# A change to a kernel

A Trainium2 kernel in Tile for eight cores. Each change is traced through the code before it is run; then its result is given, and at the end why.

## The inputs

From the reference program:

~~~python
D_MODEL = 1024
BATCH = 1
SEQ = 512
DEPTH = 1
N_MEM = 256
D_MIX = D_MODEL
D_HGRN = D_MIX // 2
D_POOL = D_MIX - D_HGRN
HGRN_HEADS = 4
HGRN_HEAD_DIM = D_HGRN // HGRN_HEADS
CHUNK = 64
POOL_WINDOWS = (2, 4, 8, 16)
POOL_GROUPS = len(POOL_WINDOWS)
POOL_GROUP_DIM = D_POOL // POOL_GROUPS
D_IN_PROJ = 4 * D_HGRN + D_POOL
D_FF = ((8 * D_MODEL // 3 + 255) // 256) * 256
XA_HEADS = 4
XA_HEAD_DIM = D_MODEL // XA_HEADS
ALPHA = (2.0 * DEPTH) ** 0.25
BETA = (8.0 * DEPTH) ** -0.25
LN_EPS = 1e-5
RMS_EPS = 1e-6
kernel_name = "hymba_hgrn2_pool_macaron_deepnorm"
_drawn_inputs = setup_float32
def setup_float32(seed: int = 0) -> dict:
    key = jax.random.key(0)
    ks = jax.random.split(key, 26)
    L = DEPTH
    nrm = lambda k, shape, scale: jax.random.normal(k, shape, jnp.float32) * scale
    return {
        "x": nrm(ks[0], (BATCH, SEQ, D_MODEL), 1.0),
        "mem": nrm(ks[1], (BATCH, N_MEM, D_MODEL), 1.0),
        "w_ffn1_in": nrm(ks[2], (L, D_MODEL, 2 * D_FF), D_MODEL ** -0.5),
        "w_ffn1_out": nrm(ks[3], (L, D_FF, D_MODEL), BETA * D_FF ** -0.5),
        "ln1_g": 1.0 + nrm(ks[4], (L, D_MODEL), 0.02),
        "ln1_b": nrm(ks[5], (L, D_MODEL), 0.02),
        "w_mix_in": nrm(ks[6], (L, D_MODEL, D_IN_PROJ), D_MODEL ** -0.5),
        "hgrn_lb": nrm(ks[7], (L + 1, D_HGRN), 0.5),
        "hgrn_gnorm": 1.0 + nrm(ks[8], (L, HGRN_HEAD_DIM), 0.02),
        "pool_w": nrm(ks[9], (L, POOL_GROUPS, POOL_GROUP_DIM, POOL_GROUP_DIM), POOL_GROUP_DIM ** -0.5),
        "pool_scale": 1.0 + nrm(ks[10], (L, D_POOL), 0.1),
        "w_mix_out": nrm(ks[11], (L, D_MIX, D_MODEL), BETA * D_MIX ** -0.5),
        "ln2_g": 1.0 + nrm(ks[12], (L, D_MODEL), 0.02),
        "ln2_b": nrm(ks[13], (L, D_MODEL), 0.02),
        "xa_wq": nrm(ks[14], (L, D_MODEL, D_MODEL), D_MODEL ** -0.5),
        "xa_wk": nrm(ks[15], (L, D_MODEL, D_MODEL), D_MODEL ** -0.5),
        "xa_wv": nrm(ks[16], (L, D_MODEL, D_MODEL), BETA * D_MODEL ** -0.5),
        "xa_wo": nrm(ks[17], (L, D_MODEL, D_MODEL), BETA * D_MODEL ** -0.5),
        "ln3_g": 1.0 + nrm(ks[18], (L, D_MODEL), 0.02),
        "ln3_b": nrm(ks[19], (L, D_MODEL), 0.02),
        "w_ffn2_in": nrm(ks[20], (L, D_MODEL, 2 * D_FF), D_MODEL ** -0.5),
        "w_ffn2_out": nrm(ks[21], (L, D_FF, D_MODEL), BETA * D_FF ** -0.5),
        "ln4_g": 1.0 + nrm(ks[22], (L, D_MODEL), 0.02),
        "ln4_b": nrm(ks[23], (L, D_MODEL), 0.02),
    }
def setup_float32(seed=0):
    import zlib
    import numpy as np
    out = dict(_drawn_inputs(seed))
    spreads = {}
    factors = {'ln1_g': 2.789,
     'hgrn_lb': 5.199,
     'hgrn_gnorm': 22.901,
     'ln2_g': 2.862,
     'ln2_b': 2.712,
     'ln3_g': 2.884,
     'ln3_b': 2.806,
     'ln4_g': 7.951,
     'ln4_b': 8.21,
     'pool_scale': 3.48}
    for name, (base, spread) in spreads.items():
        noise = np.random.default_rng([zlib.crc32(name.encode()), seed]).standard_normal(out[name].shape)
        drawn = base * np.exp(spread * noise) if base else spread * noise
        out[name] = __import__('jax').numpy.asarray(drawn.astype(out[name].dtype))
    for name, factor in factors.items():
        out[name] = (out[name] * factor).astype(out[name].dtype)
    return out
def setup_inputs():
    return {k: jnp.asarray(v).astype(jnp.bfloat16) for k, v in setup_float32(0).items()}
~~~

## The kernel

This version passes the check below. Parts that the changes do not touch are left out, as marked.

~~~python
import numpy as np
import ml_dtypes
import concourse.bass as bass
from concourse import mybir
F32 = mybir.dt.float32
BF = mybir.dt.bfloat16
ACT = mybir.ActivationFunctionType
ALU = mybir.AluOpType
AX = mybir.AxisListType
G8 = [list(range(8))]
ALPHA = 2.0 ** 0.25
KT = [(0, 128), (128, 128), (256, 96)]
SMALL = [8, 4, 2, 1]
ROWS = 80
def input_shard_spec():
    c = ("core_a", "core_b", "hbm")
    h = ("core_a", "core_b")
    return {
        "w_ffn1_out": (None, c, None),
        "w_ffn2_out": (None, c, None),
        "hgrn_lb": (None, h),
        "pool_scale": (None, h),
        "pool_w": (None, h, None, None),
        "xa_wk": (None, None, h),
        "xa_wv": (None, None, h),
    }
def _level(n, m):
    s = np.arange(n)[:, None]
    t = np.arange(n)[None, :]
    tb = t % (2 * m)
    base = t - tb
    ref = base + m - 1
    fwd = (tb >= m) & (s > ref) & (s <= t)
    bwd = (tb < m) & (s > t) & (s <= ref)
    return (fwd | bwd).astype(np.float32)
def bc(ap, dim, n):
    shape = list(ap.shape)
    shape[dim] = n
    return ap.broadcast_to(shape)
# ... lines 40 to 63 left out
        def band(tile, off):
            tt = np.arange(128)[None, :] + 128 * tile
            ss = np.arange(128)[:, None] + 128 * (tile + off)
            b = ((tt - ss >= 0) & (tt - ss < w) & (ss >= 0)) / np.minimum(tt + 1, w)
            if off == 0:
                b = b - (tt == ss)
            return b.astype(np.float32)
# ... lines 71 to 75 left out
def kernel(tc, ins, outs):
# ... lines 77 to 80 left out
    NCONST = const_np.shape[1]
    ET = mybir.EngineType
# ... lines 83 to 87 left out
    ):
        def bank(shape=(128, 512), dt=F32):
            return ps.tile(list(shape), dt, tag="bank", name="bank")
        def mm(out, l, r, start, stop):
            return nc.tensor.matmul(out, l, r, start=start, stop=stop)
        def hold(later, earlier):
            tc.add_manual_dep(later.ins, earlier.ins.name,
                              mybir.DependencyInfo(mybir.DependencyClass.Sync, mybir.DependencyReason.DATA),
                              reason="keep the queue free for the exchanges")
        wz = sb.tile([128, 512], BF, name="wz")
# ... lines 98 to 101 left out
        scratch = ps1.tile([128, 512], F32, name="scratch")
        def warm(cols):
            while cols > 0:
                n = min(cols, 512)
                mm(scratch[:, 0:n], wz[:, 0:128], wz[:, 0:n], True, True)
                cols -= n
        load = nc.sync.dma_start
        const = sb.tile([128, NCONST], BF, name="const")
        nc.gpsimd.dma_start(out=const[:, 0:128], in_=const_d[:, 0:128])
        xbuf = sb.tile([128, 8, 1024], BF, name="xbuf", tag="xbuf")
        x_sb = [xbuf[:, t, :] for t in range(4)]
        xT = xbuf[:, 4:8, :].rearrange("p a b -> p (a b)").rearrange("p (k t) -> p k t", k=8)
        def load_x(t):
            load(out=x_sb[t], in_=ins["x"][0, 128 * t : 128 * t + 128, :])
        W = {}
        def alloc_w(i):
            W[i] = (sb.tile([128, 8, 352], BF, name=f"wg{i}", tag="wg"), sb.tile([128, 8, 352], BF, name=f"wu{i}", tag="wu"),
                    sb.tile([128, 3, 1024], BF, name=f"wo{i}", tag="wo"))
        alloc_w(1)
        def load_gu(i, k, n):
            wv = ins[f"w_ffn{i}_in"][0].rearrange("(k p) c -> p k c", p=128)
            return [load(out=W[i][q][:, k : k + n, :], in_=wv[:, k : k + n, bass.ds(pid_s * 352 + 2816 * q, 352)])
                    for q in range(2)]
        def load_wo(i):
            wo = ins[f"w_ffn{i}_out"]
            return [load(out=W[i][2][:, 0:2, :], in_=wo[0, 0:256, :].rearrange("(k p) c -> p k c", p=128)),
                    load(out=W[i][2][0:96, 2, :], in_=wo[0, 256:352, :])]
        load_x(0)
# ... lines 130 to 139 left out
        vec = sb.tile([ROWS, 128], BF, name="vec")
        for n, name in enumerate(["ln1_g", "ln1_b", "ln2_g", "ln2_b", "ln3_g", "ln3_b", "ln4_g", "ln4_b"]):
            nc.gpsimd.dma_start(out=vec[8 * n : 8 * n + 8, :], in_=ins[name][0].rearrange("(a b) -> a b", b=128))
        nc.gpsimd.dma_start(out=vec[66:67, :], in_=ins["hgrn_gnorm"][:, :])
        nc.gpsimd.dma_start(out=vec[67:68, :], in_=ins["pool_scale"][:, :])
        nc.gpsimd.dma_start(out=vec[64:66, :], in_=ins["hgrn_lb"][:, :])
        lbb = sb.tile([128, 2, 128], BF, name="lbb")
        for j in range(2):
            nc.gpsimd.dma_start(out=lbb[:, j, :], in_=bc(ins["hgrn_lb"][j : j + 1, :], 0, 128))
        wmix = sb.tile([128, 8, 8, 128], BF, name="wmix", tag="wmix")
        mv = ins["w_mix_in"][0].rearrange("(k p) c -> p k c", p=128)
        def load_mix(n):
            b = [1, 2, 4, 0, 3][n]
            return load(out=wmix[:, :, n, :], in_=mv[:, :, bass.ds((pid_s // 2) * 128 + b * 512, 128)])
        wk = sb.tile([128, 8, 256], BF, name="wk")
        wv_ = sb.tile([128, 8, 256], BF, name="wv")
        def load_xa(w, n):
            return load(out=w[:], in_=ins[n][0].rearrange("(k p) c -> p k c", p=128))
        mem_sb = sb.tile([128, 1024], BF, name="mem_sb")
        per = sb.tile([128, 640], BF, name="per")
        poolw = sb.tile([128, 128], BF, name="poolw")
        wmo = sb.tile([128, 2, 1024], BF, name="wmo")
        def cst(i, n=1):
            return const[:, i * 128 : (i + n) * 128]
        ident, ones, mean_m, hmean_m, prefix, suffix = (cst(i) for i in range(6))
        masks = const[:, 13 * 128 : 13 * 128 + 160]
        blk = const[:, 13 * 128 + 160 : 13 * 128 + 288]
        rows_m = const[:, 13 * 128 + 288 : 13 * 128 + 416]
        eps5 = sb.tile([128, 2], F32, name="eps5")
        nc.gpsimd.memset(eps5[:, 0:1], 1e-5)
        nc.gpsimd.memset(eps5[:, 1:2], 1e-6)
        nc.scalar.preload_act_table_set("silu_and_others")
        def transpose_x(ts):
            for k in (0, 4):
                for t in ts:
                    pt = bank((128, 4, 128), BF)
                    for i in range(4):
                        nc.tensor.transpose(pt[:, i, :], x_sb[t][:, (k + i) * 128 : (k + i + 1) * 128], ident)
                    copy = nc.vector.tensor_copy if t % 2 == 0 else nc.scalar.copy
                    copy(xT[:, k : k + 4, t * 128 : (t + 1) * 128], pt[:])
        cols = sb.tile([128, ROWS], F32, name="cols")
        FW = {(1, 0): 32, (1, 1): 32, (2, 0): 16, (2, 1): 16, (4, 0): 32, (4, 1): 16, (4, 2): 16}
        MB = {key_: 4 for key_ in FW}
        zrecv = {}
        for key_, w in MB.items():
            F = FW[key_]
            dims = [128, 8, F, w] if key_[0] == 4 else [128, 8, w, F]
            zrecv[key_] = [sb.tile(dims, BF, name=f"zr{key_[0]}_{key_[1]}_{j}") for j in range(8 // w)]
        hg1 = sb.tile([128, 2, 8, 256], BF, name="hg1")
        hg3 = [sb.tile([128, 8, 128], BF, name=f"hg3_{j}") for j in range(4)]
        kv = sb.tile([128, 8, 512], BF, name="kv")
        og = [sb.tile([4 * FW[(4, j)], 8, 256], BF, name=f"og{j}") for j in range(3)]
        shared = [t[:] for z in zrecv.values() for t in z] + [hg1[:]] + [t[:] for t in hg3] + [kv[:]]
        shared += [t[:] for t in og]
        NS = sum(len(z) for z in zrecv.values()) + 4 + 1 + 4 + 3
        with tc.collective(replica_groups=G8, shared_outs=shared, sems=NS) as cc:
            sem = iter(cc.sems)
            def exchange(dst, src, **kw):
                s = next(sem)
                inc = cc.remote_dma_broadcast_einops(dst, src, remote_sem=s, **kw)
                cc.wait_inc(s, inc, acquire=[dst])
            def scatter(key_, j, cuts):
                w = MB[key_]
                F = FW[key_]
                x_first = key_[0] == 4
                snd = sb.tile([128, 8, w, F], BF, name=f"zs{key_[0]}_{key_[1]}_{j}", tag=f"zs{w}_{F}_{j}" + ("b" if key_ == (2, 1) else ""))
                r = None
                snd = snd[:]
                if x_first:
                    snd = snd.rearrange("p s w f -> p s (w f)").rearrange("p s (f w) -> p s f w", w=w)
                for src, m0 in cuts:
                    m = src.shape[1]
                    dst = snd[:, :, :, m0 : m0 + m] if x_first else snd[:, :, m0 : m0 + m, :]
                    if x_first:
                        dst = (dst.rearrange("p s (a u) m -> p m s a u", a=2) if F == 32 else
                               dst.rearrange("p s u m -> p m s u"))
                    elif len(src.shape) == 5:
                        dst = dst.rearrange("p s m (a u) -> p m s a u", a=2)
                    else:
                        dst = dst.rearrange("p s m u -> p m s u")
                    if j == 0 if key_ == (4, 2) else m0 % 2 if m == 1 else m0 == 2 and key_[0] == 2:
                        r = nc.vector.tensor_copy(dst, src)
                    else:
                        r = nc.scalar.copy(dst, src)
                exchange(zrecv[key_][j][:], snd, rearrange="R p S m f -> S p R m f")
                return r
            def newton(y, v, t):
                I32 = mybir.dt.int32
                nc.vector.tensor_scalar(out=t.bitcast(I32), in0=v.bitcast(I32), scalar1=1, scalar2=None,
                                        op0=ALU.logical_shift_right)
                nc.vector.tensor_scalar(out=y.bitcast(I32), in0=t.bitcast(I32), scalar1=-1.0,
                                        scalar2=float(0x5F3759DF), op0=ALU.mult, op1=ALU.add)
                for _ in range(2):
                    nc.vector.tensor_tensor(t, y, y, ALU.mult)
                    nc.vector.scalar_tensor_tensor(out=t, in0=t, scalar=-0.5, in1=v, op0=ALU.mult, op1=ALU.mult)
                    nc.vector.scalar_tensor_tensor(out=y, in0=t, scalar=1.5, in1=y, op0=ALU.add, op1=ALU.mult)
            def reduce_ln(n, c, resid, scale, ah=None, on_act=True):
                pair = n == 2
                F = 32 if pair else FW[(n, c)]
                zr, w = zrecv[(n, c)], MB[(n, c)]
                zz = sb.tile([128, 8, 2, F], BF, name=f"zz{n}{c}", tag=f"zz{c}")
                for j in range(8 // w):
                    acc = bank((128, w, F))
                    ms = slice(w * j, w * j + w)
                    for hf in range(2 if pair else 1):
                        rs = list(range(hf, 8, 2)) if pair else list(range(8))
                        dst = acc[:, :, 16 * hf : 16 * hf + 16] if pair else acc[:]
                        for i, r in enumerate(rs):
                            mm(dst, ident, zr[j][:, r, :, :], i == 0, i == len(rs) - 1)
                    zo, ai, ri = zz[:, ms, 0, :], acc[:], resid[:, ms]
                    if len(resid.shape) == 4:
                        zo, ai = (t.rearrange("p k (a u) -> p k a u", a=2) for t in (zo, ai))
                    nc.vector.scalar_tensor_tensor(out=zo, in0=ai, scalar=scale, in1=ri, op0=ALU.mult, op1=ALU.add)
                    nc.scalar.square(zz[:, ms, 1, :], zz[:, ms, 0, :])
                    if j < 8 // w - 1:
                        yield
                yield
                s4 = sb.tile([128, 4, F], F32, name=f"s4_{n}{c}", tag=f"s4{c}")
                zc = sb.tile([128, 8, F], F32, name=f"zc{n}{c}", tag=f"zc{c}")
                hn = hn2[:, :, 32 * c : 32 * c + 32] if pair else sb.tile([128, 8, F], BF, name=f"hn{n}{c}", tag=f"hn{c}")
                g = bc(cols[:, 16 * (n - 1) : 16 * (n - 1) + 8].unsqueeze(2), 2, F)
                b = bc(cols[:, 16 * (n - 1) + 8 : 16 * n].unsqueeze(2), 2, F)
                if pair:
                    cs = slice(32 * c, 32 * c + 32)
                    sm = bank((128, F))
                    for k in range(8):
                        mm(sm[:], mean_m, zz[:, k, 0, :], k == 0, k == 7)
                    nc.vector.tensor_tensor(zc[:], zz[:, :, 0, :], bc(sm[:].unsqueeze(1), 1, 8), ALU.subtract)
                    nc.vector.tensor_tensor(zg2[:, :, cs], zc[:], g, ALU.mult)
                    nc.scalar.square(s4[:, 0, :], sm[:])
                    yield
                    sm = bank((128, F))
                    for k in range(8):
                        mm(sm[:], mean_m, zz[:, k, 1, :], k == 0, k == 7)
                    yield
                    nc.vector.tensor_tensor(s4[:, 1, :], sm[:], s4[:, 0, :], ALU.subtract)
                    nc.vector.tensor_scalar(out=s4[:, 1, :], in0=s4[:, 1, :], scalar1=0.0, scalar2=None, op0=ALU.max)
                    nc.scalar.activation(s4[:, 2, :], s4[:, 1, :], ACT.Ln, bias=eps5[:, 0:1])
                    nc.scalar.activation(y2[:, cs], s4[:, 2, :], ACT.Exp, scale=-0.5)
                    yield
                    nc.gpsimd.tensor_tensor(zc[:], zc[:], g, ALU.mult)
                    nc.gpsimd.tensor_tensor(zc[:], zc[:], bc(y2[:, cs].unsqueeze(1), 1, 8), ALU.mult)
                    nc.gpsimd.tensor_tensor(hn, zc[:], b, ALU.add)
                    yield
                    return
                sm = bank((128, F))
                st = bank((128, 2, F))
                for k in range(8):
                    mm(sm[:], mean_m, zz[:, k, 0, :], k == 0, k == 7)
                for k in range(8):
                    mm(st[:].rearrange("p a u -> p (a u)"), mean_m, zz[:, k].rearrange("p a u -> p (a u)"),
                       k == 0, k == 7)
                nc.scalar.square(s4[:, 0, :], st[:, 0, :])
                nc.vector.tensor_tensor(zc[:], zz[:, :, 0, :], bc(sm[:].unsqueeze(1), 1, 8), ALU.subtract)
                nc.vector.tensor_tensor(s4[:, 1, :], st[:, 1, :], s4[:, 0, :], ALU.subtract)
                y = s4[:, 2, :]
                if on_act:
                    nc.vector.tensor_scalar(out=s4[:, 1, :], in0=s4[:, 1, :], scalar1=0.0, scalar2=None, op0=ALU.max)
                    nc.scalar.activation(y, s4[:, 1, :], ACT.Ln, bias=eps5[:, 0:1])
                    nc.scalar.activation(y, y, ACT.Exp, scale=-0.5)
                else:
                    nc.vector.tensor_scalar(out=s4[:, 1, :], in0=s4[:, 1, :], scalar1=0.0, scalar2=1e-5,
                                            op0=ALU.max, op1=ALU.add)
                    newton(y, s4[:, 1, :], s4[:, 3, :])
                nc.vector.tensor_tensor(zc[:], zc[:], g, ALU.mult)
                if pair:
                    yield
                yield
                np_ = 2 if n == 1 else 1
                for p in range(np_):
                    kw = 8 // np_
                    sl = slice(kw * p, kw * p + kw)
                    nc.vector.tensor_tensor(zc[:, sl, :], zc[:, sl, :], bc(y.unsqueeze(1), 1, kw), ALU.mult)
                    nc.vector.tensor_tensor(hn[:, sl, :], zc[:, sl, :], b[:, sl, :], ALU.add)
                    if n == 1:
                        dst = hg1[:, c, sl, :].rearrange("p k (j r u) -> p (k j) r u", j=2, u=16)
                        src = hn[:, sl, :].rearrange("p k (j u) -> p (k j) u", j=2)
                        exchange(dst, src, repeat="R p q u -> S p q R u")
                yield
                if n == 1:
                    nc.vector.tensor_scalar(out=ah, in0=hn[:], scalar1=ALPHA, scalar2=None, op0=ALU.mult)
            acts, hns = {}, {}
            hn2 = sb.tile([128, 8, 64], BF, name="hn2")
            y2 = sb.tile([128, 64], F32, name="y2")
            def gate(n, c, i, m, g, u, t=slice(None)):
                a, sg = acts[(n, c)]
                r = nc.scalar.activation(sg[0:m, i, t], g, ACT.Silu)
                nc.vector.tensor_tensor(a[0:m, i, t], sg[0:m, i, t], u, ALU.mult)
                return r
            def alloc_act(n, c):
                N = 8 * FW[(n, c)]
                acts[(n, c)] = (sb.tile([128, 3, N], BF, name=f"act{n}{c}", tag=f"act{c}"),
                                sb.tile([128, 3, N], BF, name=f"sg{n}{c}", tag=f"sg{c}"))
            def gate_up_k(n, c, mov):
                wg, wu, _ = W[min(n, 2)]
                alloc_act(n, c)
                pg = [bank((128, 256)) for _ in KT]
                pu = [bank((128, 256)) for _ in KT]
                for k in range(8):
                    for i, (c0, m) in enumerate(KT):
                        mm(pg[i][0:m, :], wg[:, k, c0 : c0 + m], mov(k), k == 0, k == 7)
                        mm(pu[i][0:m, :], wu[:, k, c0 : c0 + m], mov(k), k == 0, k == 7)
                for i, (c0, m) in enumerate(KT):
                    gate(n, c, i, m, pg[i][0:m, :], pu[i][0:m, :])
            def gate_up_i(n, c, i, mov, t=None):
                if i == 0 and not t:
                    alloc_act(n, c)
                c0, m = KT[i]
                N = 8 * FW[(n, c)] if t is None else 128
                p = bank((128, 2, N))
                for q, w in enumerate(W[min(n, 2)][0:2]):
                    for k in range(8):
                        r = mov(k)
                        o = p[0:m, q, :]
                        if len(r.shape) == 3:
                            o = o.rearrange("p (r x) -> p r x", r=8)
                        mm(o, w[:, k, c0 : c0 + m], r, k == 0, k == 7)
                return gate(n, c, i, m, p[0:m, 0, :], p[0:m, 1, :],
                            slice(None) if t is None else slice(128 * t, 128 * t + 128))
            def down(n, c, hooks={}):
                wo = W[min(n, 2)][2]
                a = acts[(n, c)][0]
                w = MB[(n, c)]
                r = None
                F = FW[(n, c)]
                for j in range(8 // w):
                    cuts = []
                    mts = range(w * j, w * j + w) if n == 1 else range(j, 8, 2)
                    if F == 16:
                        pos = [bank((128, 1, 128)) for _ in mts]
                        for ks in ((0, 1), (2,)):
                            for q, mt in enumerate(mts):
                                for i in ks:
                                    m = KT[i][1]
                                    mm(pos[q][:, 0, :], wo[0:m, i, mt * 128 : (mt + 1) * 128], a[0:m, i, :], i == 0, i == 2)
                        cuts = [(po[:].rearrange("p m (s x) -> p m s x", s=8), q) for q, po in enumerate(pos)]
                    else:
                        for q, mt in enumerate(mts):
                            if q % 2 == 0:
                                po = bank((128, 2, 256))
                            for i, (c0, m) in enumerate(KT):
                                mm(po[:, q % 2, :], wo[0:m, i, mt * 128 : (mt + 1) * 128], a[0:m, i, :], i == 0, i == 2)
                            if q % 2:
                                o = po[:]
                                cuts.append((o.rearrange("p m (j s u) -> p m s j u", j=2, u=16), q - 1))
                            if mt in hooks:
                                hooks[mt]()
                    r = scatter((n, c), j, cuts)
                    if F == 16 and j in hooks:
                        hooks[j]()
                return r
            def out_proj(n, c, w, act):
                for j in range(2):
                    cuts = []
                    for m0 in (0, 2):
                        po = bank((128, 2, 128))
                        for q in range(2):
                            mt = 4 * j + m0 + q
                            for i in range(2):
                                mm(po[:, q, :], w[:, i, mt * 128 : (mt + 1) * 128], act[i], i == 0, i == 1)
                        cuts.append((po[:].rearrange("p m (s u) -> p m s u", u=16), m0))
                    r = scatter((n, c), j, cuts)
                return r
            def xmov(hf):
                return lambda k: xT[:, k, 256 * hf : 256 * hf + 256]
            load(out=mem_sb[:], in_=ins["mem"][0, bass.ds((pid_s % 2) * 128, 128), :])
            load_xa(wk, "xa_wk")
            load_mix(0)
            load_mix(1)
            EX = sb.tile([128, 4, 8, 128], BF, name="E")
            E, QL = EX[:, 0:2], EX[:, 2:4, 0:7]
            KL = sb.tile([128, 2, 8, 128], BF, name="KL")
            nc.vector.memset(QL[:, :, 0:3, :], 0.0)
            nc.vector.memset(KL[:, :, 0:3, :], 0.0)
            warm(2560)
            transpose_x((0, 1))
            gate_up_k(1, 0, xmov(0))
# ... lines 417 to 425 left out
            memT = sb.tile([128, 8, 128], BF, name="memT")
# ... lines 427 to 432 left out
            h0 = sb.tile([128, 8, 2, 32], BF, name="h0")
            for hf in range(2):
                nc.vector.tensor_scalar(
# ... lines 436 to 438 left out
                    scalar1=ALPHA, scalar2=None, op0=ALU.mult)
            pv = bank((128, ROWS), BF)
            nc.tensor.transpose(pv[:, 0:68], vec[0:68, :], ident[0:68, 0:68])
            nc.vector.tensor_copy(cols[:, 0:68], pv[:, 0:68])
            ah1 = sb.tile([128, 8, 2, 2, 16], BF, name="ah1")
            ah2 = sb.tile([128, 8, 64], BF, name="ah2")
            lbt = sb.tile([128, 3, 128], F32, name="lbt")
# ... lines 446 to 449 left out
            def own(k, t0=0, nt=256):
                return hg1[:, bass.ds(th, 1), k, t0 : t0 + nt].rearrange("p h t -> p (h t)")
            def prev(k, t0=0, nt=256):
                return hg1[:, 0, k, t0 : t0 + nt]
            e = sb.tile([128, 4, 128], F32, name="e", tag="e")
            l2 = sb.tile([128, 4, 128], F32, name="l2", tag="l2")
            la = sb.tile([128, 4, 128], F32, name="la", tag="la")
            kk = sb.tile([128, 4, 128], F32, name="kk", tag="kk")
            lf = sb.tile([128, 4, 128], BF, name="lf")
            key = sb.tile([128, 4, 128], BF, name="key")
            iv = sb.tile([128, 4, 256], BF, name="iv")
            def forget_mm(p):
                src = own if p else prev
                pf = bank((128, 2, 128))
                for t in range(2):
                    for k in range(8):
                        mm(pf[:, t, :], src(k, 128 * t, 128), wmix[:, k, 0, :], k == 0, k == 7)
                return pf
            def forget_log(p, pf):
                sl = slice(2 * p, 2 * p + 2)
                first = nc.scalar.activation(e[:, sl, :], pf[:], ACT.Exp, scale=-1.0)
                nc.vector.tensor_scalar(out=e[:, sl, :], in0=e[:, sl, :], scalar1=1e18, scalar2=None, op0=ALU.min)
                nc.scalar.activation(l2[:, sl, :], e[:, sl, :], ACT.Ln, bias=1.0)
                nc.vector.tensor_tensor(la[:, sl, :], e[:, sl, :], lb2, ALU.mult)
                nc.scalar.activation(la[:, sl, :], la[:, sl, :], ACT.Ln, bias=1.0)
                nc.vector.tensor_tensor(kk[:, sl, :], e[:, sl, :], olb2, ALU.mult)
                nc.vector.tensor_tensor(lf[:, sl, :], la[:, sl, :], l2[:, sl, :], ALU.subtract)
                return first
            def forget_key(p):
                sl = slice(2 * p, 2 * p + 2)
                nc.scalar.activation(l2[:, sl, :], l2[:, sl, :], ACT.Exp, scale=-1.0)
                nc.vector.tensor_tensor(key[:, sl, :], kk[:, sl, :], l2[:, sl, :], ALU.mult)
            def values_mm(p):
                src = own if p else prev
                piv = bank((128, 2, 256))
                for t in range(2):
                    for k in range(8):
                        mm(piv[:, t, :], src(k, 128 * t, 128), wmix[:, k, 1:3, :].rearrange("p n c -> p (n c)"),
                           k == 0, k == 7)
                return piv
            S0 = sb.tile([128, 128], BF, name="S0")
# ... lines 491 to 500 left out
            kvs = sb.tile([128, 512], BF, name="kvs")
# ... lines 502 to 523 left out
            flag = sb.tile([128, 1], F32, name="flag")
# ... lines 525 to 530 left out
            wq = sb.tile([128, 8, 1024], BF, name="wq", tag="xbuf")
            for k in range(0, 8, 2):
                load(out=wq[:, k : k + 2, :], in_=ins["xa_wq"][0, 128 * k : 128 * k + 256, :].rearrange("(k p) c -> p k c", p=128))
            qg = sb.tile([128, 2, 256], F32, name="qg", tag="qg")
            sqg = sb.tile([128, 2, 256], BF, name="sqg")
            pqg = [bank((128, 256)) for _ in range(2)]
            def qg_mm(n):
                for k in range(8):
                    mm(pqg[n][:], wmix[:, k, 3 + n, :], own(k), k == 0, k == 7)
                nc.scalar.activation(qg[:, n], pqg[n][:], ACT.Exp, scale=-1.0)
            def cap(n):
                nc.vector.tensor_scalar(out=qg[:, n], in0=qg[:, n], scalar1=1e18, scalar2=None, op0=ALU.min)
            def sig(n):
                nc.scalar.activation(qg[:, n], qg[:, n], ACT.Ln, bias=1.0)
                nc.scalar.activation(qg[:, n], qg[:, n], ACT.Exp, scale=-1.0)
            def gated(n):
                nc.vector.tensor_tensor(sqg[:, n], pqg[n][:], qg[:, n], ALU.mult)
            qs = sqg[:, 0, :]
            def exponents(j):
                pa, pb = bank((128, 4, 128)), bank((128, 4, 128))
                mm(pa[:].rearrange("p a b -> p (a b)"), lf[:, 2 + j, :], cst(6, 4), True, True)
                mm(pb[:, 0:3, :].rearrange("p a b -> p (a b)"), lf[:, 2 + j, :], cst(10, 3), True, True)
                mm(pb[:, 3, :], lf[:, 2 + j, :], suffix if j == 0 else prefix, True, True)
                nc.scalar.activation(E[:, j, 0:4, :], pa[:], ACT.Exp)
                nc.scalar.activation(E[:, j, 4:8, :], pb[:], ACT.Exp)
            def own_values(t):
                piv = bank((128, 256))
                for k in range(8):
                    mm(piv[:], own(k, 128 * t, 128), wmix[:, k, 1:3, :].rearrange("p n c -> p (n c)"), k == 0, k == 7)
                nc.scalar.copy(iv[:, 2 + t, :], piv[:])
# ... lines 561 to 570 left out
            esf = sb.tile([128, 2, 128], BF, name="esf")
            ksf = sb.tile([128, 2, 128], BF, name="ksf")
# ... lines 573 to 576 left out
            kkm = sb.tile([128, 2, 128], BF, name="kkm")
# ... lines 578 to 586 left out
            Ep = sb.tile([128, 256], BF, name="Ep")
# ... lines 588 to 602 left out
            ST = [sb.tile([128, 128], BF, name=f"ST{j}") for j in range(3)]
            q128 = sb.tile([128, 128], BF, name="q128")
            k128 = sb.tile([128, 128], BF, name="k128")
            qp = sb.tile([128, 256], BF, name="qp")
            osq = sb.tile([128, 256], BF, name="osq")
            o1 = sb.tile([128, 256], F32, name="o1")
            rr = sb.tile([128, 256], F32, name="rr")
            om = sb.tile([128, 256], BF, name="om")
            Sm = sb.tile([128, 2, 5, 32], BF, name="Sm")
            Sd = sb.tile([128, 2, 32], BF, name="Sd")
            Sx = sb.tile([128, 2, 128], BF, name="Sx")
            pl = sb.tile([128, 256], BF, name="pl")
            pm = sb.tile([128, 256], BF, name="pm")
# ... lines 616 to 632 left out
            def mix_out(j):
                js = slice(128 * j, 128 * j + 128)
                po[j] = bank((128, 128))
                mm(po[j][:], S0[:], qp[:, js], True, False)
                if j == 1:
                    mm(po[1][:], iv[:, 2, 0:128], ST[2][:], False, False)
                mm(po[j][:], iv[:, 2 + j, 0:128], ST[j][:], False, True)
                nc.scalar.square(osq[:, js], po[j][:])
            def norm():
                pms = bank((128, 256))
                for j in range(2):
                    js = slice(128 * j, 128 * j + 128)
                    mm(pms[:, js], hmean_m, osq[:, js], True, True)
                nc.scalar.activation(rr[:], pms[:], ACT.Ln, bias=eps5[:, 1:2])
                nc.scalar.activation(rr[:], rr[:], ACT.Exp, scale=-0.5)
            def out_rows():
                for j in range(2):
                    js = slice(128 * j, 128 * j + 128)
                    nc.vector.scalar_tensor_tensor(out=o1[:, js], in0=po[j][:], scalar=cols[:, 66:67], in1=sqg[:, 1, js],
                                                   op0=ALU.mult, op1=ALU.mult)
                for j in range(2):
                    js = slice(128 * j, 128 * j + 128)
                    nc.vector.tensor_tensor(om[:, js], o1[:, js], rr[:, js], ALU.mult)
# ... lines 656 to 698 left out
            b16 = sb.tile([128, 8], BF, name="b16")
            bq = sb.tile([128, 8], F32, name="bq")
# ... lines 701 to 704 left out
            def q_bias(i, ks):
                for m in range(8):
                    for k in ks:
                        mm(pbq[:, i, m : m + 1], wq[:, k, m * 128 : (m + 1) * 128], b16[:, k : k + 1], k == ks[0], k == ks[-1])
# ... lines 709 to 716 left out
            wxo = sb.tile([128, 8, 1024], BF, name="wxo", tag="wmix")
# ... lines 718 to 726 left out
            zg2 = sb.tile([128, 8, 64], BF, name="zg2", tag="kk")
            qT = sb.tile([128, 8, 64], BF, name="qT")
            qf = sb.tile([128, 8, 64], F32, name="qf", tag="e")
            pq = [bank((128, 4, 64)) for _ in range(2)]
            def q_proj(c, h):
                cs = slice(32 * c, 32 * c + 32)
                for m in range(4):
                    for k in range(8):
                        mm(pq[h][:, m, cs], wq[:, k, (4 * h + m) * 128 : (4 * h + m + 1) * 128], zg2[:, k, cs], k == 0, k == 7)
            for c in (0, 0, 0, 0, 1, 1):
                next(g[c])
# ... lines 738 to 745 left out
            next(g[1])
            nc.gpsimd.tensor_scalar(out=ah2[:], in0=hn2[:], scalar1=ALPHA, scalar2=None, op0=ALU.mult)
            for h in range(2):
                hs = slice(4 * h, 4 * h + 4)
                nc.vector.scalar_tensor_tensor(out=qf[:, hs], in0=pq[h][:], scalar=1.0 / 16, in1=bc(y2[:].unsqueeze(1), 1, 4), op0=ALU.mult, op1=ALU.mult)
                nc.vector.tensor_tensor(qT[:, hs], qf[:, hs], bc(bq[:, hs].unsqueeze(2), 2, 64), ALU.add)
            warm(700)
            pss = [bank((128, 256)) for _ in range(2)]
            pe = sb.tile([128, 2, 256], F32, name="pe", tag="qg")
            pb_ = sb.tile([128, 2, 256], BF, name="pb_")
            mx = sb.tile([128, 2, 2], F32, name="mx")
            ppt = [bank((128, 2, 128), BF) for _ in range(2)]
            pT = sb.tile([128, 2, 2, 128], BF, name="pT")
# ... lines 759 to 764 left out
            for a in range(2):
                nc.vector.tensor_reduce(mx[:, a, 0:1], pss[a][:], axis=AX.X, op=ALU.max, negate=True)
                nc.scalar.activation(pe[:, a], pss[a][:], ACT.Exp, bias=mx[:, a, 0:1], accum_out=mx[:, a, 1:2])
            for a in range(2):
                nc.vector.reciprocal(mx[:, a, 1:2], mx[:, a, 1:2])
                nc.vector.tensor_scalar(out=pb_[:, a], in0=pe[:, a], scalar1=mx[:, a, 1:2], scalar2=None, op0=ALU.mult)
            for a in range(2):
                warm(1200 if a == 0 else 300)
                for t in range(2):
                    nc.tensor.transpose(ppt[a][:, t, :], pb_[:, a, 128 * t : 128 * t + 128], ident)
                nc.vector.tensor_copy(pT[:, a], ppt[a][:])
            oa = sb.tile([128, 8, 64], BF, name="oa")
            for a in range(2):
                pao = bank((128, 4, 64))
                warm(200)
                for b in range(2):
                    h = 2 * a + b
                    for v in range(2):
                        for t in range(2):
                            mm(pao[:, 2 * b + v, :], kv[:, 2 * h + t, 256 + 128 * v : 384 + 128 * v],
                               pT[:, a, t, 64 * b : 64 * b + 64], t == 0, t == 1)
                nc.scalar.copy(oa[:, 4 * a : 4 * a + 4], pao[:])
            warm(400)
            zz = sb.tile([128, 8, 2, 64], BF, name="zz3")
            for m0, n in ((0, 4), (4, 2), (6, 2)):
                acc = bank((128, n, 64))
                ms = slice(m0, m0 + n)
                for m in range(n):
                    for k in range(8):
                        mm(acc[:, m, :], wxo[:, k, (m0 + m) * 128 : (m0 + m + 1) * 128], oa[:, k, :], k == 0, k == 7)
                nc.vector.tensor_tensor(zz[:, ms, 0, :], acc[:], ah2[:, ms], ALU.add)
                nc.scalar.square(zz[:, ms, 1, :], zz[:, ms, 0, :])
            sm3 = bank((128, 64))
            for k in range(8):
                mm(sm3[:], mean_m, zz[:, k, 0, :], k == 0, k == 7)
            warm(300)
            st = bank((128, 2, 64))
            for k in range(8):
                mm(st[:].rearrange("p a u -> p (a u)"), mean_m, zz[:, k].rearrange("p a u -> p (a u)"), k == 0, k == 7)
            hn3 = [sb.tile([128, 8, 16], BF, name=f"hn3{g}") for g in range(4)]
            zc3 = [sb.tile([128, 8, 32], F32, name=f"zc3{p}", tag=f"zc{p}") for p in range(2)]
            def ln3_centre(p, xs=slice(0, 32)):
                cs = slice(32 * p + xs.start, 32 * p + xs.stop)
                nc.vector.tensor_tensor(zc3[p][:, :, xs], zz[:, :, 0, cs], bc(sm3[:, cs].unsqueeze(1), 1, 8), ALU.subtract)
            def ln3_gain(p, xs=slice(0, 32)):
                nc.vector.tensor_tensor(zc3[p][:, :, xs], zc3[p][:, :, xs],
                                        bc(cols[:, 32:40].unsqueeze(2), 2, xs.stop - xs.start), ALU.mult)
            def ln3_out(g):
                z = zc3[g // 2][:, :, 16 * (g % 2) : 16 * (g % 2) + 16]
                nc.vector.tensor_tensor(z, z, bc(s4[:, 2, 16 * g : 16 * g + 16].unsqueeze(1), 1, 8), ALU.mult)
                zi, bi = (t.rearrange("p (a q) x -> p a q x", q=2) for t in (z, bc(cols[:, 40:48].unsqueeze(2), 2, 16)))
                nc.vector.tensor_tensor(hn3[g][:].rearrange("p (q a) x -> p a q x", q=2), zi, bi, ALU.add)
                exchange(hg3[g][:], hn3[g][:].rearrange("p k x -> p (k x)"), repeat="R p f -> S p R f")
            s4 = sb.tile([128, 3, 64], F32, name="s43")
            nc.scalar.square(s4[:, 0, :], st[:, 0, :])
            lo, hi = slice(0, 16), slice(16, 32)
            ln3_centre(0, lo)
            ln3_gain(0, lo)
            ln3_centre(0, hi)
            nc.vector.tensor_tensor(s4[:, 1, :], st[:, 1, :], s4[:, 0, :], ALU.subtract)
            nc.vector.tensor_scalar(out=s4[:, 1, :], in0=s4[:, 1, :], scalar1=0.0, scalar2=None, op0=ALU.max)
            nc.scalar.activation(s4[:, 2, :], s4[:, 1, :], ACT.Ln, bias=eps5[:, 0:1])
            nc.scalar.activation(s4[:, 2, :], s4[:, 2, :], ACT.Exp, scale=-0.5)
            nc.scalar.preload_act_table_set("silu_and_others")
            ln3_gain(0, hi)
            ln3_out(0)
            ln3_out(1)
            ln3_centre(1)
            ln3_gain(1)
            ln3_out(2)
            ln3_out(3)
            def run(g):
                for _ in g:
                    pass
            def mov2(j):
                v = hg3[j][:].rearrange("p r (k x) -> p r k x", k=8)
                return lambda k: v[:, :, 4 * (k % 2) + k // 2, :]
            AH = 1.1875
            ids = sb.tile([128, 3, 129], BF, name="ids", tag="kk")
            for i, f in enumerate((AH, ALPHA - AH, 0.5)):
                nc.gpsimd.tensor_scalar(out=ids[:, i, 0:128], in0=ident, scalar1=f, scalar2=None, op0=ALU.mult)
                nc.gpsimd.memset(ids[:, i, 128:129], f)
            gB, bB = (sb.tile([128, 256], BF, name=n + "B") for n in ("ln4_g", "ln4_b"))
            for n, t in (("ln4_g", gB), ("ln4_b", bB)):
                load(out=t[:], in_=bc(ins[n][0].rearrange("(a c) -> a c", a=4).unsqueeze(0), 0, 32))
            bm = sb.tile([128, 128], F32, name="bm")
            orows = {}
            hx = [sb.tile([128, 2, FW[(4, j)], 4], BF, name=f"hx{j}") for j in range(3)]
            def ln4(j, on_act=True):
                F = FW[(4, j)]
                P = 4 * F
                zt = sb.tile([128, 514], F32, name=f"zt{j}", tag=["e", "l2", "la"][j])
                t = zt[0:P, 0:256].rearrange("p (q c) -> p q c", q=2)
                zg = t if j == 0 else zt[0:P, 256:512].rearrange("p (q c) -> p q c", q=2)
                z = [zt[0:P, 256 + 129 * q : 385 + 129 * q] for q in range(2)]
                sm, sq = (sb.tile([P, 2], F32, name=f"{n}4{j}") for n in ("sm", "sq"))
                v = sb.tile([P, 3], F32, name=f"v4{j}")
                orow = sb.tile([P, 256], BF, name=f"orow{j}")
                totals = []
                acc = [bank((P, 129)) for _ in range(2)]
                for q in range(2):
                    for i_ in range(2):
                        mm(acc[q][:], hx[j][:, q].rearrange("p x a -> p (x a)"), ids[:, i_, :], i_ == 0, False)
                yield
                for q in range(2):
                    for r in range(8):
                        mm(acc[q][:], zrecv[(4, j)][q][:, r].rearrange("p x a -> p (x a)"), ids[:, 2, :], False, r == 7)
                    if j == 0:
                        nc.vector.tensor_copy(z[q], acc[q][:])
                        total = z[q][:, 128:129]
                    else:
                        nc.vector.tensor_copy(sm[:, q : q + 1], acc[q][:, 128:129])
                        total = sm[:, q : q + 1]
# ... lines 878 to 890 left out
                def centre(q):
                    nc.vector.scalar_tensor_tensor(out=zg[:, q, :], in0=z[q][:, 0:128], scalar=m1,
                                                   in1=gB[0:P, 128 * q : 128 * q + 128], op0=ALU.subtract, op1=ALU.mult)
                centre(0)
                yield
                msq = bank((P, 1))
                for q in range(2):
                    mm(msq[:], bm[0:P, 0:P], sq[:, q : q + 1], q == 0, q == 1)
                nc.vector.tensor_scalar(out=v[:, 1:2], in0=msq[:], scalar1=v[:, 0:1], scalar2=0.0,
                                        op0=ALU.subtract, op1=ALU.max)
                nc.scalar.activation(v[:, 1:2], v[:, 1:2], ACT.Ln, bias=eps5[0:P, 0:1])
                nc.scalar.activation(v[:, 1:2], v[:, 1:2], ACT.Exp, scale=-0.5)
                yield
                centre(1)
                yield
                orows[j] = nc.vector.scalar_tensor_tensor(out=orow[:], in0=zg.rearrange("p q c -> p (q c)"), scalar=v[:, 1:2], in1=bB[0:P], op0=ALU.mult, op1=ALU.add)
                exchange(og[j][:], orow[:], repeat="R p f -> S p R f")
            def write(j):
                d = None
                for h, r0 in enumerate([(0, 256), (128,), (384,)][j]):
                    d = nc.sync.dma_start(
                        out=outs[0][0, r0 : r0 + 128, :].rearrange("(r u) (a c) -> (u a) r c", u=16, a=4),
                        in_=og[j][64 * h : 64 * h + 64])
                    if h:
                        hold(d, orows[2])
                return d
            for g in range(4):
                o = hx[max(g - 1, 0)][:, :, 16 * (g == 1) : 16 * (g == 1) + 16, :]
                nc.vector.tensor_copy(o.rearrange("p q x a -> p q a x"), hn3[g][:].rearrange("p (q a) x -> p q a x", q=2))
            warm(7000)
            for g in range(2):
                for i in range(3):
                    gate_up_i(4, 0, i, mov2(g), g)
            gate_up_i(4, 1, 0, mov2(2))
            down(4, 0)
            nc.vector.tensor_copy(bm[:], rows_m)
            gate_up_i(4, 1, 1, mov2(2))
            gate_up_i(4, 1, 2, mov2(2))
            ln = [ln4(j) for j in range(3)]
            gate_up_i(4, 2, 0, mov2(3))
            down(4, 1)
            next(ln[0])
            next(ln[0])
            next(ln[0])
            gate_up_i(4, 2, 1, mov2(3))
            next(ln[0])
            next(ln[0])
            gate_up_i(4, 2, 2, mov2(3))
            nc.scalar.preload_act_table_set("natural_log_exp_and_others")
            next(ln[0])
            down(4, 2, {0: lambda: next(ln[0])})
# ... lines 942 to 950 left out
~~~

## The check

Each version is built for the chip and then run in the instruction-level simulator with its race detector on. The run must end, and the outputs must be finite and agree with the reference within bounds. A version can fail by a data race, a semaphore race, a deadlock, NaN or inf, wrong values, a read of memory that it has not written, or a refusal by the build. The simulator fills memory that was never written with NaN and refuses most reads of bytes that still belong to an earlier tile. Tile gives a tile its slot at its first write; tiles of one tag take their slots in the order in which the code first writes them, while other ready work may be reordered; a deadlock over slots is found when the kernel is built.

## Change 1, to the kernel above

~~~diff
--- before.py
+++ after.py
@@ -191,7 +191,7 @@
         og = [sb.tile([4 * FW[(4, j)], 8, 256], BF, name=f"og{j}") for j in range(3)]
         shared = [t[:] for z in zrecv.values() for t in z] + [hg1[:]] + [t[:] for t in hg3] + [kv[:]]
         shared += [t[:] for t in og]
-        NS = sum(len(z) for z in zrecv.values()) + 4 + 1 + 4 + 3
+        NS = sum(len(z) for z in zrecv.values()) + 4 + 1 + 5 + 3
         with tc.collective(replica_groups=G8, shared_outs=shared, sems=NS) as cc:
             sem = iter(cc.sems)
             def exchange(dst, src, **kw):
@@ -354,6 +354,16 @@
                         if len(r.shape) == 3:
                             o = o.rearrange("p (r x) -> p r x", r=8)
                         mm(o, w[:, k, c0 : c0 + m], r, k == 0, k == 7)
+                if n == 4:
+                    a, sg = acts[(n, c)]
+                    ts = slice(128 * t, 128 * t + 128) if t is not None else slice(None)
+                    x = c + 1 if t is None else t
+                    pv = p[0:m].rearrange("p q (r x) -> p q r x", r=8)
+                    for q in range(2):
+                        nc.vector.tensor_tensor(pv[:, q], pv[:, q], yr[0:m, :, 16 * x : 16 * x + 16], ALU.mult)
+                    nc.scalar.activation(sg[0:m, i, ts], p[0:m, 0, :], ACT.Silu, bias=bgu[0:m, 0, i : i + 1])
+                    return nc.vector.scalar_tensor_tensor(out=a[0:m, i, ts], in0=p[0:m, 1, :], scalar=bgu[0:m, 1, i : i + 1],
+                                                          in1=sg[0:m, i, ts], op0=ALU.add, op1=ALU.mult)
                 return gate(n, c, i, m, p[0:m, 0, :], p[0:m, 1, :],
                             slice(None) if t is None else slice(128 * t, 128 * t + 128))
             def down(n, c, hooks={}):
@@ -798,41 +808,42 @@
             for k in range(8):
                 mm(sm3[:], mean_m, zz[:, k, 0, :], k == 0, k == 7)
             warm(300)
-            st = bank((128, 2, 64))
-            for k in range(8):
-                mm(st[:].rearrange("p a u -> p (a u)"), mean_m, zz[:, k].rearrange("p a u -> p (a u)"), k == 0, k == 7)
             hn3 = [sb.tile([128, 8, 16], BF, name=f"hn3{g}") for g in range(4)]
             zc3 = [sb.tile([128, 8, 32], F32, name=f"zc3{p}", tag=f"zc{p}") for p in range(2)]
-            def ln3_centre(p, xs=slice(0, 32)):
-                cs = slice(32 * p + xs.start, 32 * p + xs.stop)
-                nc.vector.tensor_tensor(zc3[p][:, :, xs], zz[:, :, 0, cs], bc(sm3[:, cs].unsqueeze(1), 1, 8), ALU.subtract)
-            def ln3_gain(p, xs=slice(0, 32)):
-                nc.vector.tensor_tensor(zc3[p][:, :, xs], zc3[p][:, :, xs],
-                                        bc(cols[:, 32:40].unsqueeze(2), 2, xs.stop - xs.start), ALU.mult)
-            def ln3_out(g):
+            s4 = sb.tile([128, 3, 64], F32, name="s43")
+            yb = zrecv[(1, 0)][0][:].rearrange("p r m f -> p (r m f)")[:, 0:1024]
+            yr = yb.bitcast(F32).rearrange("p (r x) -> p r x", r=8)
+            def ln3_rows(g):
+                x = slice(16 * g, 16 * g + 16)
                 z = zc3[g // 2][:, :, 16 * (g % 2) : 16 * (g % 2) + 16]
-                nc.vector.tensor_tensor(z, z, bc(s4[:, 2, 16 * g : 16 * g + 16].unsqueeze(1), 1, 8), ALU.mult)
-                zi, bi = (t.rearrange("p (a q) x -> p a q x", q=2) for t in (z, bc(cols[:, 40:48].unsqueeze(2), 2, 16)))
-                nc.vector.tensor_tensor(hn3[g][:].rearrange("p (q a) x -> p a q x", q=2), zi, bi, ALU.add)
+                nc.vector.tensor_tensor(z, zz[:, :, 0, x], bc(sm3[:, x].unsqueeze(1), 1, 8), ALU.subtract)
+                zi, gi = (t.rearrange("p (a q) x -> p a q x", q=2) for t in (z, bc(cols[:, 32:40].unsqueeze(2), 2, 16)))
+                nc.vector.tensor_tensor(hn3[g][:].rearrange("p (q a) x -> p a q x", q=2), zi, gi, ALU.mult)
                 exchange(hg3[g][:], hn3[g][:].rearrange("p k x -> p (k x)"), repeat="R p f -> S p R f")
-            s4 = sb.tile([128, 3, 64], F32, name="s43")
-            nc.scalar.square(s4[:, 0, :], st[:, 0, :])
-            lo, hi = slice(0, 16), slice(16, 32)
-            ln3_centre(0, lo)
-            ln3_gain(0, lo)
-            ln3_centre(0, hi)
-            nc.vector.tensor_tensor(s4[:, 1, :], st[:, 1, :], s4[:, 0, :], ALU.subtract)
+            nc.scalar.square(s4[:, 0, :], sm3[:])
+            ln3_rows(0)
+            ln3_rows(1)
+            sq3 = bank((128, 64))
+            for k in range(8):
+                mm(sq3[:], mean_m, zz[:, k, 1, :], k == 0, k == 7)
+            nc.vector.tensor_tensor(s4[:, 1, :], sq3[:], s4[:, 0, :], ALU.subtract)
             nc.vector.tensor_scalar(out=s4[:, 1, :], in0=s4[:, 1, :], scalar1=0.0, scalar2=None, op0=ALU.max)
             nc.scalar.activation(s4[:, 2, :], s4[:, 1, :], ACT.Ln, bias=eps5[:, 0:1])
             nc.scalar.activation(s4[:, 2, :], s4[:, 2, :], ACT.Exp, scale=-0.5)
             nc.scalar.preload_act_table_set("silu_and_others")
-            ln3_gain(0, hi)
-            ln3_out(0)
-            ln3_out(1)
-            ln3_centre(1)
-            ln3_gain(1)
-            ln3_out(2)
-            ln3_out(3)
+            exchange(yb.rearrange("p (r f) -> p r f", r=8), s4[:, 2, :].bitcast(BF), repeat="R p f -> S p R f")
+            ln3_rows(2)
+            ln3_rows(3)
+            b3 = sb.tile([128, 8], BF, name="b3")
+            nc.vector.tensor_copy(b3[:], cols[:, 40:48])
+            bgu = sb.tile([128, 2, 3], F32, name="bgu")
+            pb3 = bank((128, 2, 3))
+            for q, w in enumerate(W[2][0:2]):
+                for i, (c0, m) in enumerate(KT):
+                    for k in range(8):
+                        mm(pb3[0:m, q, i : i + 1], w[:, k, c0 : c0 + m], b3[:, k : k + 1], k == 0, k == 7)
+            for i, (c0, m) in enumerate(KT):
+                nc.vector.tensor_copy(bgu[0:m, :, i], pb3[0:m, :, i])
             def run(g):
                 for _ in g:
                     pass
@@ -914,10 +925,16 @@
                     if h:
                         hold(d, orows[2])
                 return d
-            for g in range(4):
-                o = hx[max(g - 1, 0)][:, :, 16 * (g == 1) : 16 * (g == 1) + 16, :]
-                nc.vector.tensor_copy(o.rearrange("p q x a -> p q a x"), hn3[g][:].rearrange("p (q a) x -> p q a x", q=2))
-            warm(7000)
+            for p in range(2):
+                nc.gpsimd.tensor_tensor(zc3[p][:], zc3[p][:], bc(cols[:, 32:40].unsqueeze(2), 2, 32), ALU.mult)
+                nc.gpsimd.tensor_tensor(zc3[p][:], zc3[p][:], bc(s4[:, 2, 32 * p : 32 * p + 32].unsqueeze(1), 1, 8), ALU.mult)
+                for g in (2 * p, 2 * p + 1):
+                    o = hx[max(g - 1, 0)][:, :, 16 * (g == 1) : 16 * (g == 1) + 16, :]
+                    z, b = (t.rearrange("p (a q) x -> p q a x", q=2) for t in (
+                        zc3[p][:, :, 16 * (g % 2) : 16 * (g % 2) + 16], bc(cols[:, 40:48].unsqueeze(2), 2, 16)))
+                    for q in range(2):
+                        nc.gpsimd.tensor_tensor(o[:, q].rearrange("p x a -> p a x"), z[:, q], b[:, q], ALU.add)
+            warm(1500)
             for g in range(2):
                 for i in range(3):
                     gate_up_i(4, 0, i, mov2(g), g)
~~~

### Trace

1. The diff, hunk by hunk.
 - `NS` grows by one semaphore.
 - `gate_up_i` gets an `n == 4` branch. It multiplies both halves of the PSUM tile `p` by `yr`, then runs Silu with bias `bgu`, then a fused add and multiply into `a`.
 - The LN3 section drops `st`, `ln3_centre`, `ln3_gain` and `ln3_out`. It adds `yb`/`yr` (views of `zrecv[(1, 0)][0]`), `ln3_rows`, bank tile `sq3`, one exchange of `s4[:, 2, :]`, tiles `b3` and `bgu`, and bank tile `pb3`.
 - The `hx` fill moves from VectorE copies of `hn3` to GpSimd arithmetic on `zc3`, and `warm(7000)` becomes `warm(1500)`.

2. Semaphore count. Before: 14 scatters from `zrecv` (7 keys, 8/4 = 2 each), 4 for `hg1` (c = 0, 1 times p = 0, 1), 1 for `kv`, 4 for `hg3`, 3 for `og`. The change adds one call, `exchange(yb.rearrange(...), s4[:, 2, :].bitcast(BF), ...)`, so 4 becomes 5. Each call takes `next(sem)` once, in the same trace order on every core. The added semaphore has one user and one wait. This closes.

3. Shapes of the new exchange. `zrecv[(1, 0)][0]` is `[128, 8, w, F]` with w = 4 and F = 32, so 1024 bf16 per partition. `[:, 0:1024]` takes all of it, and as F32 it is 512 = 8 × 64. The source is 64 fp32 seen as 128 bf16. The destination `p (r f)` with r = 8 gives f = 128. That is the same shape pair as `hg3[g]` `[128, 8, 128]` from a `[128, 128]` source. The bytes lie in a tile that is already in `shared`.

4. Can a remote core write `yb` while this core still reads the first contents? The earlier reader is `mm(dst, ident, zr[j][:, r, :, :], ...)` in `reduce_ln(1, 0, ...)`. Follow core A as the slow reader and core B as the sender. A's matmuls feed `acc`, then `zz`, `hn`, and A's `exchange(dst, src, repeat="R p q u -> S p q R u")` into `hg1[:, 0]` of every core.
 B reads `hg1[:, 0, k, ...]` through `prev` and waits for all eight senders there. The forget and value path feeds the mixer, the residual, LN2, attention, `zz3`, `sm3` and finally B's `s4`. B's send of `s4` therefore follows A's read through a chain of semaphores, and holds for any A and B. Part of the chain (scores, decay) is left out, but LN2 takes data from all cores through `zrecv[(2, c)]`, which gives a second such chain.

5. Can the new remote write meet the first scatter's remote write into these bytes? A reduced those bytes only after `cc.wait_inc` for the first scatter. The chain of step 4 starts after that wait, so the two writes are ordered. Locally, `acquire=[dst]` makes the new arrival a write to that tile, and the `yr` readers depend on it. `yb` is sliced from the same tile object, so the dependency is under its name.

6. Who writes `s4` before the send? `s4[:, 0, :]` is written by a square of `sm3`; `s4[:, 1, :]` by `sq3` minus it, then clamped; `s4[:, 2, :]` by Ln and Exp. `mean_m` gives a mean on all partitions, as the old `st[:, 0, :]` did. No later line printed writes `s4`, so the transfer's source stays intact.

7. Is the algebra right? Old input to the matmul: (z − mean)·y·g + b. New input: (z − mean)·g, and after the matmul y·(W·x) + W·b. y depends only on the token, so it commutes with the contraction. `bgu` must be W·b: `b3` copies `cols[:, 40:48]`, which is `ln3_b` (rows 40 to 47 of `vec`, sixth name), column k holding elements 128k to 128k+127. The weight view is `(k p) c`, so `w[:, k]` pairs with `b3[:, k]`.
 The gain is `cols[:, 32:40]`, `ln3_g`. `hn3` keeps the `(q a)` order, which `mov2` undoes by `4 * (k % 2) + k // 2`.

8. Column mapping of `yr`. `mov2(j)` yields `[p, r, x]` with 16 x per sender, so a column is 16r + x, matching `pv` = `p q (r x) -> p q r x`. For (4, 0), t = 0 and 1 give x = 0, 1, hence token groups 0 and 1. For (4, 1), t is None, x = c + 1 = 2, with `mov2(2)`. For (4, 2), x = 3, with `mov2(3)`. With t given, N = 128; with None, 8 × 16 = 128. The test `t is not None` treats t = 0 correctly, and `alloc_act` still fires at i = 0, t = 0 through `not t`.

9. Legality and order in the new branch. `tensor_tensor` has one PSUM input and one SBUF input and writes fp32 to PSUM, within the Trainium skill's PSUM page: VectorE writes 4-byte types there and may take at most one PSUM tensor input. The Silu reads `p[0:m, 0, :]` after VectorE has written it. Both touch one bank, and the framework orders same-tile accesses across engines. The last VectorE op takes `p` from PSUM, `sg` from SBUF and a `[m, 1]` scalar. All SBUF inputs start at partition 0. Row counts 128, 128, 96 agree with the rows written to `bgu`.

10. `pb3` accumulation. Six groups of eight one-column matmuls run one after another in one bank. The PSUM page says `first_mm` clears bits over the bank's quadrants, not data. Group (0, 0) is finished when (0, 1) clears its bits, so nothing is lost; no two groups are open together. Rows 96 to 127 of column i = 2 are neither written nor read: `bgu[0:m, :, i]` uses m = 96.

11. Is `W[2]` there at this point? No line from the LN3 section to the first `gate_up_i(4, ...)` allocates or loads it, and the old code read it there. Its allocation thus precedes the hunk. The earlier read waits on the loads; nothing printed makes those loads wait on LN3.

12. Banks. `st` goes and `sq3` and `pb3` come, in code order after `sm3`. `sm3` is released after `ln3_rows(3)`; `sq3` after one subtraction; `pb3` after three copies. None of these takes data from a later bank tile, and the `bank` tag has seven slots (`bufs=7`), so there is no slot cycle.

13. GpSimd block. `zc3`, `cols`, `s4` and `hx` are all SBUF, so the ban on PSUM is kept. `zc3[p]` is multiplied in place only after `ln3_rows` has read it into `hn3`; same-tile tracking orders that. Could the eight Q7 cores read stale partitions? Every operand is partition-aligned, so of GpSimd's own results each core reads only what it wrote.
 For g = 0, 1 the x slices of `hx[0]` are 0:16 and 16:32; g = 2, 3 fill `hx[1]`, `hx[2]`. `z` as `p (a q) x -> p q a x` selects k = 2a + q, the same elements as before, now with y and b applied.

14. Activation tables. Ln and Exp precede `preload_act_table_set("silu_and_others")`, and the new branch uses only Silu. The removed `lo`/`hi` and helpers have no printed later use. Added space is 16 and 24 bytes of data per partition, before padding.

15. Forecast. The riskiest access is the reuse of `zrecv[(1, 0)][0]` as a remote destination. It is closed by the `hg1` exchange, which every core must receive before it can send y. No printed line shows a missing writer, wrong index or unordered pair. What remains is the builder's handling of the size-changing bitcast on an exchange source, and the tolerance. A pass is expected.

Verdict before the run: it passes the check (chance of passing: 83 in 100).

### Result

The version produced NaN or inf.

~~~text
concourse.bass_interp.WorkerFailure: Worker process crashed during simulation: 2 (exit code 1), 3 (exit code 1), 7 (exit code 1)
Worker 2 raised bass_rust.NonfiniteError: s43_1487 has 128 nan elements, 0.78125%
(The other workers' errors are in this exception's `raised`, and on stderr.)
~~~

## Trying a fix

Worker 2 reports 128 nan elements, 0.78125%, in `s43_1487`. That makes 16384 elements, the size of `s4[:, 2, :].bitcast(BF)`, `[128, 128]`. The send's source is therefore checked as bf16. Each fp32 of y is split into two bf16; the low one holds mantissa bits, and where bits 7 to 14 are all ones it reads as NaN or inf. `mean_m` repeats a token's y on all partitions, so one such token gives 128. Cores hold different tokens, so not every worker need crash. The added `exchange(yb..., s4[:, 2, :].bitcast(BF), ...)` sets it off. A repair can send the same bytes under their true type on both sides. `yr` is already that fp32 view; rounding y to bf16 would give up precision. No other printed exchange bitcasts.

~~~diff
--- before.py
+++ after.py
@@ -832,5 +832,5 @@
             nc.scalar.activation(s4[:, 2, :], s4[:, 2, :], ACT.Exp, scale=-0.5)
             nc.scalar.preload_act_table_set("silu_and_others")
-            exchange(yb.rearrange("p (r f) -> p r f", r=8), s4[:, 2, :].bitcast(BF), repeat="R p f -> S p R f")
+            exchange(yr, s4[:, 2, :], repeat="R p f -> S p R f")
             ln3_rows(2)
             ln3_rows(3)
~~~

With `yr` `[128, 8, 64]` and `s4[:, 2, :]` `[128, 64]`, both fp32, the transfer reads finite values of y; bytes, semaphore and ordering stay the same. No tile is added. The new risk is that a bitcast view of a bf16 tile in `shared` is now the remote destination and the acquired buffer, which the builder may refuse. The first run stopped before the FFN, so its race and value checks are still open. A pass remains likely. Chance of passing: 82 in 100.

The patched version passed the check.

The pass confirms that the fp32-typed send is accepted, and the race and value checks left open are now met. The same bytes move in the same order, so the patch only quiets the check and gives up nothing; it was not run on a chip. "The first run stopped before the FFN" is true only of the second: `gate_up_k(1, 0, xmov(0))` comes earlier. That workers 3 and 7 met the same fault is inferred.

## Why change 1 failed

The runs bear out that the simulator tests a transfer's elements in the dtype of the access. Before the change `s4` was read only as fp32, and LN3 sent `hn3`, values computed as bf16.

On a chip only the checker objects: both sides were bf16, and the Trainium skill's DMA page has a cast only where source and destination dtypes differ (not run).

The trace in hindsight. Step 3 stated nothing false, but it stopped short of the fault. It noted "The source is 64 fp32 seen as 128 bf16", checked shape and byte count, and closed. It never asked whether the simulator tests the transferred elements for NaN in that dtype, a point that the text of the check does not settle. The printed code showed the rest: Exp output has arbitrary low mantissa bits. A low word is a bf16 NaN in 254 of 65536 patterns. With 64 tokens on each of eight cores, 512 low words give about two expected, so under a finiteness test in the view's dtype a failure was likely.

Step 6 traced who writes `s4` but not what its bits mean as bf16. Step 15 came near, naming "the size-changing bitcast on an exchange source", yet put the risk on the builder rather than on the finiteness test.

Steps 4 and 5, on reuse of `zrecv[(1, 0)][0]`, are consistent with the patched version, which keeps that destination and passes.

To carry over. When a change sends fp32 data through a narrower floating-point view, read the low halves as numbers in that dtype. A byte-exact copy can still trip a finiteness check, with odds set by how many distinct values are sent.
